# A change to a kernel

A Trainium2 kernel in raw Bass. Each change is traced through the code before it is run; then its result is given, and at the end why.

## The inputs

From the reference program:

~~~python
D_MODEL = 1024
BATCH = 1
SEQ = 512
DEPTH = 1
EXPAND = 2
D_MIX = EXPAND * D_MODEL
HEAD_DIM = 64
D_SSM = D_MIX // 2
D_ATT = D_MIX - D_SSM
H_SSM = D_SSM // HEAD_DIM
H_ATT = D_ATT // HEAD_DIM
SSM_GROUPS = 2
SSM_HPG = H_SSM // SSM_GROUPS
D_STATE = 128
CONV_K = 4
CONV_DIM = D_SSM + 2 * SSM_GROUPS * D_STATE
SSD_CHUNK = 128
DT_MIN = 0.001
DT_MAX = 0.1
ATT_BLOCK = 128
N_EXPERT_GROUPS = 4
EXPERTS_PER_GROUP = 8
N_EXPERTS = N_EXPERT_GROUPS * EXPERTS_PER_GROUP
D_EXPERT = D_MODEL // 4
TOP_K_IN_GROUP = 2
EPS = 1e-6
OFF_Z = 0
OFF_XBC = OFF_Z + D_SSM
OFF_DT = OFF_XBC + CONV_DIM
OFF_Q = OFF_DT + H_SSM
OFF_K = OFF_Q + D_ATT
OFF_V = OFF_K + D_ATT
OFF_F = OFF_V + D_ATT
IN_COLS = OFF_F + H_ATT
kernel_name = "hybrid_ssd_fox_hmoe"
_drawn_inputs = setup_inputs
def setup_inputs(seed: int = 0) -> dict:
    key = jax.random.key(seed)
    ks = jax.random.split(key, 24)
    f32 = jnp.float32
    nrm = lambda k, shp, sc: (jax.random.normal(k, shp, f32) * sc).astype(f32)
    gain = lambda k, shp: 1.0 + 0.05 * jax.random.normal(k, shp, f32)
    dt0 = jnp.exp(jax.random.uniform(ks[5], (DEPTH, H_SSM), f32, np.log(DT_MIN), np.log(DT_MAX)))
    return {
        "x": jax.random.normal(ks[0], (BATCH, SEQ, D_MODEL), f32),
        "norm_mix_w": gain(ks[1], (DEPTH, D_MODEL)),
        "w_in": nrm(ks[2], (DEPTH, D_MODEL, IN_COLS), D_MODEL ** -0.5),
        "conv_w": nrm(ks[3], (DEPTH, CONV_K, CONV_DIM), CONV_K ** -0.5),
        "conv_b": nrm(ks[4], (DEPTH, CONV_DIM), 0.01),
        "dt_bias": dt0 + jnp.log(-jnp.expm1(-dt0)),
        "a_log": jnp.log(jax.random.uniform(ks[6], (DEPTH, H_SSM), f32, 1.0, 16.0)),
        "d_skip": gain(ks[7], (DEPTH, H_SSM)),
        "ssm_norm_w": gain(ks[8], (DEPTH, D_SSM)),
        "q_norm_w": gain(ks[9], (DEPTH, HEAD_DIM)),
        "k_norm_w": gain(ks[10], (DEPTH, HEAD_DIM)),
        "fox_f_bias": 3.0 + 0.5 * jax.random.normal(ks[11], (DEPTH, H_ATT), f32),
        "att_out_norm_w": gain(ks[12], (DEPTH, D_ATT)),
        "w_out": nrm(ks[13], (DEPTH, D_MIX, D_MODEL), D_MIX ** -0.5),
        "norm_ffn_w": gain(ks[14], (DEPTH, D_MODEL)),
        "w_router_group": nrm(ks[15], (DEPTH, D_MODEL, N_EXPERT_GROUPS), D_MODEL ** -0.5),
        "b_router_group": nrm(ks[16], (DEPTH, N_EXPERT_GROUPS), 0.01),
        "w_router_expert": nrm(ks[17], (DEPTH, D_MODEL, N_EXPERTS), D_MODEL ** -0.5),
        "b_router_expert": nrm(ks[18], (DEPTH, N_EXPERTS), 0.01),
        "w_expert_gate": nrm(ks[19], (DEPTH, N_EXPERTS, D_MODEL, D_EXPERT), D_MODEL ** -0.5),
        "w_expert_up": nrm(ks[20], (DEPTH, N_EXPERTS, D_MODEL, D_EXPERT), D_MODEL ** -0.5),
        "w_expert_down": nrm(ks[21], (DEPTH, N_EXPERTS, D_EXPERT, D_MODEL), D_EXPERT ** -0.5),
    }
def setup_inputs(seed=0):
    import zlib
    import numpy as np
    out = dict(_drawn_inputs(seed))
    spreads = {}
    factors = {'conv_b': 4.764, 'b_router_group': 7.827, 'b_router_expert': 6.448}
    for name, (base, spread) in spreads.items():
        noise = np.random.default_rng([zlib.crc32(name.encode()), seed]).standard_normal(out[name].shape)
        drawn = base * np.exp(spread * noise) if base else spread * noise
        out[name] = __import__('jax').numpy.asarray(drawn.astype(out[name].dtype))
    for name, factor in factors.items():
        out[name] = (out[name] * factor).astype(out[name].dtype)
    return out
~~~

## The kernel

This version passes the check below. Parts that the changes do not touch are left out, as marked.

~~~python
from contextlib import ExitStack
import concourse.bass as bass
from concourse import mybir
ALU = mybir.AluOpType
ACT = mybir.ActivationFunctionType
AX = mybir.AxisListType.X
F32 = mybir.dt.float32
F32R = mybir.dt.float32r
BF16 = mybir.dt.bfloat16
I32 = mybir.dt.int32
P = 128
D = 1024
T = 512
TC = T // P
KC = D // P
H = 16
HD = 64
# ... lines 18 to 25 left out
NG, NEG = 4, 8
NE = NG * NEG
DE = 256
EPS = 1e-6
MASKED = -1e30
CAP = 64
NPAIR = NE // 2
# ... lines 33 to 36 left out
BLK = 512
RAW = 6
HL = 10
# ... lines 40 to 43 left out
N_Z, N_XBC, N_QK, N_V, N_SO, N_AO, N_END = 0, 8, 20, 36, 44, 52, 60
# ... lines 45 to 50 left out
NSTEP = NU // 2
def attention_steps(n, k):
    first, end = ((max(0, i) * NSTEP + 53) // 54 for i in ((n - N_SO) * KC + k, (n - N_SO) * KC + k + 1))
    return range(min(first, NSTEP), min(end, NSTEP))
CV_MIX, CV_SSM, CV_ATT, CV_TAP, CV_CB, CV_Q, CV_K, CV_FFN, CV_N = 0, 8, 16, 24, 72, 84, 85, 86, 94
def hybrid_layer(nc, x, norm_mix_w, w_in, conv_w, conv_b, dt_bias, a_log, d_skip, ssm_norm_w, q_norm_w, k_norm_w,
# ... lines 57 to 60 left out
    slots_dram = nc.dram_tensor("slots", [T * NE, 4], I32).ap()
    slots_by_pos = slots_dram.rearrange("(s e) w -> s (e w)", e=NE)
    with ExitStack() as ctx:
# ... lines 64 to 75 left out
        def sem(name):
            if name not in sems:
                sems[name] = ctx.enter_context(nc.semaphore(name))
            return sems[name]
# ... lines 80 to 89 left out
        m.update(overlay("region_s", 51,
                         [("hTl", [P, KC, T], F32R), ("Btm", [P, TC, 256], F32), ("BC", [P, 4, T], F32),
                          ("up", [P, 2, T + 3], F32), ("acc", [P, 2, T], F32), ("xs", [P, 2, T], F32)],
                         [("pad_x", [P, 33 * 256], F32), ("xTl", [P, KC, T], F32R)],
                         [("pad_s", [P, 28 * 256], F32), ("dec", [P, 2, BLK], F32), ("M", [P, 2, BLK], F32), ("Xs", [P, DS], F32),
                          ("Hst", [P, DS], F32), ("y", [P, DS], F32), ("yo", [P, BLK], F32), ("cbs", [P, 256], F32)],
                         [("pad_y", [P, 16 * 256], F32), ("syTh", [P, KC, T], F32R), ("syTl", [P, KC, T], F32R)],
                         [("ayTl", [P, KC, T], F32R)],
                         [("gu2", [P, 2, 2, KC, DE], F32), ("dn2", [P, 2, 2, D], F32)]))
        m.update(overlay("region_t", 14,
                         [("sq", [P, BLK], F32), ("qn", [P, 2, BLK], F32), ("slot_init", [P, 512], I32),
                          ("wdtf", [P, KC, 32], F32), ("cb3", [P, TC, 96], BF16), ("vecs", [CV_N, P], F32)]
# ... lines 102 to 114 stand in the diff
        m.update(overlay("region_z", 16, [("zs", [P, TC, D], F32)], [("dn3", [P, 2, 2, D], F32)]))
        zs = m["zs"]
        ident, tri, stri, ones = (sb(n, [P, P]) for n in ("ident", "tri", "stri", "ones"))
        ident_b, mask_ssd, mask_att = (sb(n, [P, P], BF16) for n in ("ident_b", "mask_ssd", "mask_att"))
        hsel = sb("hsel", [96, 32], BF16)
        crow = sb("crow", [96, T], BF16)
# ... lines 121 to 125 left out
        rbias = sb("rbias", [P, NG + NE])
        sp, lf, cum, tot = (sb(n, [P, TC, 32]) for n in ("sp", "lf", "cum", "tot"))
# ... lines 128 to 132 left out
        fss, fln, rf = (sb(n, [P, 4]) for n in ("fss", "fln", "rf"))
        m.update(overlay("region_m", 1, [(n, [P, 16, 8], F32) for n in ("qss", "qr")], [(n, [P, NU], F32) for n in ("nmax", "rsum", "rinv")]))
        qss, qr, nmax, rsum, rinv = (m[n] for n in ("qss", "qr", "nmax", "rsum", "rinv"))
        iota = sb("iota", [P, CAP])
        tok = sb("tok", [P, TC])
        tok_off = sb("tok_off", [P, 2, TC])
        wpk = sb("wpk", [P, KC])
# ... lines 140 to 146 stand in the diff
        pay = sb("pay", [P, 2, TC, 4], I32)
        most = sb("most", [P, 1])
        most_i = sb("most_i", [P, 1], I32)
        slot_rows, slot_scale = m["slot_rows"], m["slot_scale"]
        slot = m["slot"]
        spare = sb("spare", [1, 1])
        ps = [ctx.enter_context(nc.psum_tensor(f"bank{i}", [P, 512], F32)) for i in range(8)]
        raw, wh, wl = m["raw"], m["wh"], m["wl"]
        xin, hTf, hTh, hTl, xTh, xTl = m["xin"], m["hTf"], m["hTh"], m["hTl"], m["xTh"], m["xTl"]
        dtfT = m["qn"][:, 0, 0:T // 2]
# ... lines 157 to 159 left out
        Pe, PT, yTf = m["Pe"], m["PT"], m["yTf"]
        ayTh, ayTl, ysq, ysum = m["ayTh"], m["ayTl"], m["ysq"], m["ysum"]
# ... lines 162 to 169 stand in the diff
            return ap.unsqueeze(len(ap.shape)).broadcast_to(list(shape))
        def slot_source(i):
# ... lines 172 to 180 left out
        def pass_read(eng, n):
            if n < N_XBC:
                eng.wait_ge(sem("z_silu"), n - N_Z + 1)
            elif n < N_QK:
                eng.wait_ge(sem("up_copied"), n - N_XBC + 1)
            elif n < N_V:
                eng.wait_ge(sem("qk_scaled"), n - N_QK + 1)
            elif n < N_SO:
                eng.wait_ge(sem("v_copied"), n - N_V + 1)
            else:
                eng.wait_ge(sem("residual_added"), n - N_SO + 1)
# ... lines 192 to 211 left out
        def chunk_banks(c):
            return (ps[2], ps[3]) if c % 2 == 0 else (ps[5], ps[6])
        def output_low(eng, k):
            low_part(eng, "yT", k, m["syTl"][:, k, :], yTf[:, k % 2, :], m["syTh"][:, k, :])
        def slots_after(n):
            b, j = divmod(n, 4)
            first = b * KC + HL
# ... lines 219 to 228 left out
        def t_read(eng, i):
            if i < T_X:
                eng.wait_ge(sem("x_mixed"), 2 * TC)
            elif i < T_QK:
                eng.wait_ge(sem("x_rows"), i - T_X + 1)
            elif i < T_SY:
                eng.wait_ge(sem("qkT_stored"), i - T_QK + 1)
            elif i < T_P:
                eng.wait_ge(sem("yT_scaled"), i - T_SY + 1)
            else:
                pt_stored(eng, i - T_P)
        def x2T_stored(eng, n):
            eng.wait_ge(sem("x2T_front"), n)
            eng.wait_ge(sem("x2T_back"), n)
        def pt_stored(eng, v):
            eng.wait_ge(sem("pt_stored_act" if v % 2 == 0 else "pt_stored_dve"), v // 2 + 1)
# ... lines 245 to 251 stand in the diff
            sp.dma_start(raw[:, i % RAW, :], slot_source(i)).then_inc(sem(f"raw_in{i % RAW}"), 16)
        def gate_up_in(eng, p, r4):
            if isinstance(p, int):
                if p < NPAIR - 1:
                    eng.wait_ge(sem(f"gu_in{p % NGU}"), 64 * (p // NGU + 1))
                return m[f"gu{p % NGU}"]
            b = r4 % 2
            eng.wait_ge(sem(f"gu_in{b}"), (p - b) * 32 + 64 * (len(range(b, NPAIR - 1, NGU)) + 1 - NPAIR // 2))
            return m[f"gu{b}"]
        def down_in(eng, p, r4):
            if isinstance(p, int):
                eng.wait_ge(sem(f"dn_in{p % NDN}"), 32 * (p // NDN + 1))
                return m[f"dn{p % NDN}"]
            b = r4 % 2
            eng.wait_ge(sem(f"dn_in{b}"), (p - b) * 16 + 32 * (len(range(b, NPAIR, NDN)) + 1 - NPAIR // 2))
            return m[f"dn{b}"]
        def load_gate_up(sp, p, b, wrap=False, parts=(0, 1, 2, 3)):
# ... lines 269 to 275 left out
        def load_last_gate_up(sp):
            p = NPAIR - 1
            for part in range(2):
                rows = slice(part * KC // 2, (part + 1) * KC // 2)
# ... lines 280 to 283 left out
        def load_down(sp, p, b, wrap=False):
            e = p % NPAIR if wrap else p
            for half in range(2):
                src = w_expert_down[0][bass.ds(e + half * NPAIR, 1)].rearrange("e (p k) n -> p (e k n)", p=P)
                sp.dma_start(m[f"dn{b}"][:, half, :, :].rearrange("p k n -> p (k n)"), src).then_inc(sem(f"dn_in{b}"), 16)
# ... lines 289 to 295 stand in the diff
        block = ctx.enter_context(nc.Block())
        @block.sync
        def _(sp):
# ... lines 299 to 317 left out
            def load_router():
                sp.dma_start(rbias[:, 0:NG], b_router_group[0].partition_broadcast(P)).then_inc(sem("small_in"), 16)
# ... lines 320 to 344 left out
            sp.dma_start(zs[:, :, :], x.rearrange("(c p) d -> p c d", p=P)).then_inc(sem("residual_in"), 16)
# ... lines 346 to 354 left out
            for c in range(TC):
                sp.wait_ge(sem("residual_added"), 12 + c + 1)
# ... lines 357 to 362 stand in the diff
            sp.wait_ge(sem("x2_out"), 16 * TC)
            sp.wait_ge(sem("out_stored"), 16 * TC)
            sp.wait_ge(sem("f_squared"), TC)
            sp.wait_ge(sem("x2_transposed"), 2 * TC)
# ... lines 367 to 369 left out
            for p in range(4, NPAIR + 1):
# ... lines 371 to 377 left out
                elif p < NPAIR:
# ... lines 379 to 385 stand in the diff
                    for b in range(2):
# ... lines 387 to 396 left out
        def _(pool):
            count = [0]
            def step():
                count[0] += 1
                return count[0]
# ... lines 402 to 482 left out
            def sum_squares(hp):
                pool.wait_ge(sem("ay_squared"), hp + 1)
                if hp:
                    pool.wait_ge(sem("ay_summed"), hp)
                    pool.tensor_tensor(ysum[:], ysum[:], ysq[:], ALU.add).then_inc(sem("ay_summed"), 1)
# ... lines 488 to 490 left out
            pool.tensor_tensor(wr[:], wr[:], over(cvec[:, CV_FFN:CV_FFN + KC], P, KC, NG + NE), ALU.mult).then_inc(sem("wr_scaled"), 1)
# ... lines 492 to 501 left out
            lows(KC * 13 + HL, NSLOT)
            pool.wait_ge(sem("f_rstd"), TC)
            for k in range(2):
# ... lines 505 to 514 stand in the diff
                pool.wait_ge(sem("slots_cleared"), 16)
                pool.wait_ge(sem("payload_ready"), 1)
                for k in range(2):
                    for c in range(TC):
                        pool.indirect_dma_start(
                            out=slots_dram[:, :], out_offset=bass.IndirectOffsetOnAxis(ap=dest_i[:, k, c:c + 1], axis=0),
                            in_=pay[:, k, c, :], in_offset=None).then_inc(sem("slots_moved"), 16)
                pool.wait_ge(sem("slots_moved"), 16 * (2 * TC))
            def held(n):
                pool.wait_ge(sem("pool_seq"), n + count[0])
                pool.tensor_tensor(spare[0:1, 0:1], ones[0:1, 0:1], ones[0:1, 0:1], ALU.mult).then_inc(sem("pool_seq"), 1)
            def gather(p):
# ... lines 527 to 529 left out
                pool.indirect_dma_start(out=m["xg"][:, j, :], out_offset=None, in_=x2_dram[:, :],
                                        in_offset=bass.IndirectOffsetOnAxis(ap=slot_rows[:, p:p + 1], axis=0),
                                        bounds_check=T - 1, oob_is_err=False).then_inc(sem(f"xg_in{j}"), 16)
# ... lines 533 to 558 left out
            def scatter_more(p, r4, n):
# ... lines 560 to 564 left out
                pool.indirect_dma_start(out=out[:, :], out_offset=bass.IndirectOffsetOnAxis(ap=slot[:, r4, 1:2], axis=0),
                                        in_=m["yrow"][:, j, :], in_offset=None, bounds_check=T - 1, oob_is_err=False,
                                        compute_op=ALU.add).then_inc(sem(f"rows_out{j}"), 16)
# ... lines 568 to 573 left out
            for p in range(NPAIR):
                if p + 4 < NPAIR:
                    gather(p + 4)
# ... lines 577 to 583 stand in the diff
                        for j in range(2):
                            gather_more(it * 4 + (r4 + j), r4 + j, it * 12 + (3 * r4 + 2 * j - 3 * NPAIR), (it // (NPAIR // 4)) * CAP)
# ... lines 586 to 590 left out
        def _(act):
# ... lines 592 to 597 left out
            def high(i):
# ... lines 599 to 601 left out
                act.activation(wh[:, i % HL, :], raw[:, i % RAW, :], ACT.Copy).then_inc(sem("w_high"), 1)
# ... lines 603 to 653 left out
            def silu_x(f):
                act.wait_ge(sem("conv_done"), f + 1)
                if f < 8:
                    if f >= 2:
                        act.wait_ge(sem("x_transposed"), f - 1)
                    dst = xs[:, f % 2, :]
                else:
                    dst = BC[:, f - 8, :]
# ... lines 662 to 685 left out
            def qk_store(i):
                act.wait_ge(sem("qk_transposed"), i + 1)
                b, c = (i // 4) % 2, i % 4
                dst = (qT if i < 8 else kT)[:, 4 * b:4 * b + 4, c * P:(c + 1) * P]
# ... lines 690 to 729 left out
            def p_exp(v):
# ... lines 731 to 734 left out
                act.activation(Pe[:, v % 3, 0:n], ps[4 + v % 3][:, 0:n], ACT.Exp, bias=nmax[:, v:v + 1],
                               accum_out=rsum[:, v:v + 1]).then_inc(sem("p_exp"), 1)
# ... lines 737 to 790 left out
            def x2T_store(c):
                act.wait_ge(sem("x2_transposed"), 2 * c + 1)
                if c >= 2:
                    act.wait_ge(sem("logits_done"), c - 1)
                act.activation(x2T[:, c % 2, 0:4, :].rearrange("p k t -> p (k t)"), chunk_banks(c)[0][:], ACT.Copy)\
# ... lines 796 to 802 stand in the diff
                    x2T_store(c)
            act.wait_ge(sem("router_exponents"), 1)
            act.activation(gex[:], gex[:], ACT.Exp).then_inc(sem("router_exps"), 1)
            act.wait_ge(sem("router_exponents"), 2)
            act.activation(e2, e2, ACT.Exp).then_inc(sem("router_exps"), 1)
# ... lines 808 to 819 left out
            def rows_scale(p, j, gates):
# ... lines 821 to 823 left out
                act.activation(m["yrow"][:, j, 0:BLK], ps[6][:], ACT.Copy, scale=gates).then_inc(sem("y_scaled_act"), 1)
# ... lines 825 to 829 left out
            act.wait_ge(sem("scales_in_slots"), 1)
# ... lines 831 to 842 left out
        def _(pe):
# ... lines 844 to 913 left out
            def small_sums():
                pe.wait_ge(sem("dtf_copied"), 2)
                for c in range(TC):
                    at = slice(c // 2 * HD, c // 2 * HD + 32)
# ... lines 918 to 920 left out
            def small_cums():
# ... lines 922 to 924 left out
                flat = lf[:].rearrange("p c h -> p (c h)")
# ... lines 926 to 955 left out
            def seg(c, w):
# ... lines 957 to 959 left out
                for h in range(4 * w, 4 * w + 4):
                    dst = ps[5 + w % 2][:, (h % 4) * P:(h % 4 + 1) * P]
# ... lines 962 to 964 left out
            def diag(c, w):
# ... lines 966 to 972 left out
                for h in range(4 * w, 4 * w + 4):
                    at = (h % 8) * HD
# ... lines 975 to 1105 left out
            def x2_transpose(c):
                pe.wait_ge(sem("residual_added"), 12 + c + 1)
                if c >= 2:
                    x2T_stored(pe, c - 1)
                for k in range(KC):
                    last = pe.transpose(chunk_banks(c)[k // 4][:, k % 4 * P:(k % 4 + 1) * P], zs[:, c, k * P:(k + 1) * P], ident[:])
                    if k % 4 == 3:
# ... lines 1113 to 1133 stand in the diff
                        last = pe.matmul(ps[4][:, c:c + 1], ysum[:, c * P:(c + 1) * P], ones[:, 0:1], start=True, stop=True)
# ... lines 1135 to 1155 stand in the diff
                pe.wait_ge(sem(f"xg_in{j}"), (p - j) * 8 + 16)
                if not isinstance(p, int) or p >= 1:
# ... lines 1158 to 1185 left out
            def down(p, r4):
# ... lines 1187 to 1192 left out
                for nb in range(2):
                    for q in range(2):
                        for half in range(2):
                            r = slice(half * CAP, (half + 1) * CAP)
                            at = q * P + half * CAP
# ... lines 1198 to 1219 left out
        def _(dve):
            count = [0]
            def step():
                count[0] += 1
                return count[0]
            dve.memset(eps[:], EPS).then_inc(sem("eps_set"), 1)
            dve.wait_ge(sem("eps_set"), 1)
            dve.memset(up[:, :, 0:3], 0.0).then_inc(sem("dve_seq"), 1)
            dve.wait_ge(sem("dve_seq"), step())
# ... lines 1229 to 1240 left out
            dve.tensor_copy(cvec[:, 0:KC], ps[7][:, 0:KC]).then_inc(sem("dve_seq"), 1)
            dve.wait_ge(sem("dve_seq"), step())
# ... lines 1243 to 1278 left out
            for half in range(2):
                at = slice(half * HD, half * HD + 32)
                dve.tensor_copy(dtfT[at, :], ps[5][at, 0:T // 2]).then_inc(sem("dtf_copied"), 1)
            dve.wait_ge(sem("cvec_done"), 2)
            dve.tensor_copy(cvec[:, KC:], ps[4][:, KC:CV_N]).then_inc(sem("dve_seq"), 1)
            dve.wait_ge(sem("dve_seq"), step())
            dve.scalar_tensor_tensor(out=qkw[:], in0=cvec[:, CV_Q:CV_Q + 1], scalar=HD ** -0.5, in1=cvec[:, CV_K:CV_K + 1],
                                     op0=ALU.mult, op1=ALU.mult).then_inc(sem("dve_seq"), 1)
            dve.wait_ge(sem("dve_seq"), step())
# ... lines 1288 to 1291 left out
                                  brow[:].unsqueeze(1).broadcast_to([P, 2, 32]), ALU.add).then_inc(sem("dve_seq"), 1)
                last = step()
            dve.wait_ge(sem("dve_seq"), last)
            dve.tensor_scalar(u[:, :, H:], u[:, :, H:], -1.0, None, ALU.mult).then_inc(sem("dve_seq"), 1)
            dve.wait_ge(sem("dve_seq"), step())
# ... lines 1297 to 1302 left out
            dve.reciprocal(rw[:], w1[:]).then_inc(sem("dve_seq"), 1)
            dve.wait_ge(sem("dve_seq"), step())
            dve.scalar_tensor_tensor(out=cor[:], in0=w1[:], scalar=-1.0, in1=ew[:], op0=ALU.add, op1=ALU.subtract)\
                .then_inc(sem("dve_seq"), 1)
            dve.wait_ge(sem("dve_seq"), step())
            dve.tensor_tensor(cor[:], cor[:], rw[:], ALU.mult).then_inc(sem("dve_seq"), 1)
            dve.wait_ge(sem("dve_seq"), step())
            dve.wait_ge(sem("dt_acts"), 3)
            dve.tensor_tensor(sp[:], ab[:], cor[:], ALU.subtract).then_inc(sem("dve_seq"), 1)
            dve.wait_ge(sem("dve_seq"), step())
            dve.scalar_tensor_tensor(out=sp[:], in0=u[:], scalar=0.0, in1=sp[:], op0=ALU.max, op1=ALU.add)\
                .then_inc(sem("dve_seq"), 1)
            dve.wait_ge(sem("dve_seq"), step())
# ... lines 1316 to 1318 left out
                .then_inc(sem("dve_seq"), 1)
            dve.wait_ge(sem("dve_seq"), step())
# ... lines 1321 to 1325 left out
            dve.tensor_copy(cum[:], ps[7][:, 0:P].rearrange("p (c h) -> p c h", c=TC)).then_inc(sem("dve_seq"), 1)
            dve.wait_ge(sem("dve_seq"), step())
            dve.tensor_copy(tot[:], ps[7][:, P:2 * P].rearrange("p (c h) -> p c h", c=TC)).then_inc(sem("dve_seq"), 1)
            dve.wait_ge(sem("dve_seq"), step())
            for c in range(TC - 1):
                dve.tensor_tensor(cum[:, c + 1:, H:], cum[:, c + 1:, H:],
                                  tot[:, c:c + 1, H:].broadcast_to([P, TC - 1 - c, H]), ALU.add).then_inc(sem("dve_seq"), 1)
                dve.wait_ge(sem("dve_seq"), step())
            dve.tensor_scalar(cum[:, :, H:], cum[:, :, H:], -1.0, None, ALU.mult).then_inc(sem("dve_seq"), 1)
            dve.wait_ge(sem("dve_seq"), step())
            dve.tensor_scalar(ncum[:], cum[:, :, 0:H], -1.0, None, ALU.mult).then_inc(sem("dve_seq"), 1)
            dve.wait_ge(sem("dve_seq"), step())
            dve.tensor_tensor(res[:, :, 0:H], tot[:, :, 0:H], cum[:, :, 0:H], ALU.subtract).then_inc(sem("ends_known"), 1)
            dve.wait_ge(sem("ends_known"), 1)
            dve.tensor_copy(cb3[:, :, 0:32], cum[:]).then_inc(sem("dve_seq"), 1)
            dve.wait_ge(sem("dve_seq"), step())
            dve.tensor_tensor(u[:], cum[:], cb3[:, :, 0:32], ALU.subtract).then_inc(sem("dve_seq"), 1)
            dve.wait_ge(sem("dve_seq"), step())
            dve.tensor_copy(cb3[:, :, 32:64], u[:]).then_inc(sem("dve_seq"), 1)
            dve.wait_ge(sem("dve_seq"), step())
            dve.tensor_tensor(u[:], u[:], cb3[:, :, 32:64], ALU.subtract).then_inc(sem("dve_seq"), 1)
            dve.wait_ge(sem("dve_seq"), step())
# ... lines 1348 to 1352 left out
            def conv(f):
# ... lines 1354 to 1359 left out
                    .then_inc(sem("dve_seq"), 1)
                dve.wait_ge(sem("dve_seq"), step())
                for t in (2, 1, 0):
                    ins = dve.scalar_tensor_tensor(out=a, in0=up[:, f % 2, t:t + T], scalar=tap[t], in1=a, op0=ALU.mult, op1=ALU.add)
                    if t:
                        ins.then_inc(sem("dve_seq"), 1)
                        dve.wait_ge(sem("dve_seq"), step())
                ins.then_inc(sem("conv_done"), 1)
            def x_rows(f):
                dve.wait_ge(sem("x_transposed"), f + 1)
                dst = X[:, :, f * P:(f + 1) * P] if f < 8 else Btm[:, :, (f - 8) * P:(f - 7) * P]
# ... lines 1371 to 1423 left out
                        .then_inc(sem("dve_seq"), 1)
                    dve.wait_ge(sem("dve_seq"), step())
# ... lines 1426 to 1455 left out
            def add_residual(i):
                n = N_SO + i
                dve.wait_ge(sem("pass_done"), n + 1)
                r = rs_s if i < 8 else rs_a
                dst = zs[:, i % 4, (i // 4 % 2) * BLK:(i // 4 % 2 + 1) * BLK]
                dve.scalar_tensor_tensor(out=dst, in0=ps[n % 2][:], scalar=r[:, i % 4:i % 4 + 1], in1=dst, op0=ALU.mult, op1=ALU.add)\
                    .then_inc(sem("residual_added"), 1)
# ... lines 1463 to 1469 left out
                dve.reciprocal(rinv[:, pair], rsum[:, pair]).then_inc(sem("dve_seq"), 1)
                dve.wait_ge(sem("dve_seq"), step())
# ... lines 1472 to 1499 left out
            for n in range(N_SO, N_AO):
# ... lines 1501 to 1518 left out
                add_residual(n - N_SO)
            dve.wait_ge(sem("ya_rstd"), 1)
            dve.wait_ge(sem("small_in"), 16 * 7)
# ... lines 1522 to 1621 stand in the diff
            def tokens_copy(p, j):
# ... lines 1623 to 1625 left out
                dve.tensor_tensor(m["xgT"][:, j, 4:8, :], ps[3][:].rearrange("p (k t) -> p k t", k=4), over(wpk[:, 4:8], P, 4, P), ALU.mult)\
# ... lines 1627 to 1638 left out
            def rows_scale(p, j, gates):
# ... lines 1640 to 1642 left out
                dve.tensor_scalar(m["yrow"][:, j, BLK:], ps[7][:], gates, None, ALU.mult).then_inc(sem("y_scaled_dve"), 1)
# ... lines 1644 to 1679 left out
~~~

## The check

Each version is built for the chip and then run in the instruction-level simulator with its race detector on. The run must end, and the outputs must be finite and agree with the reference within bounds. A version can fail by a data race, a semaphore race, a deadlock, NaN or inf, wrong values, a read of memory that it has not written, or a refusal by the build. The simulator fills memory that was never written with NaN and refuses most reads of bytes that still belong to an earlier tile.

## Change 1, to the kernel above

~~~diff
--- before.py
+++ after.py
@@ -102,13 +102,11 @@
                          + [(n, [P, TC, 32], F32) for n in ("u", "ab", "ew", "w1", "rw", "cor", "res")],
                          [("Pe", [P, 3, T], F32), ("PT", [P, 2, T], F32), ("yTf", [P, 2, T], F32)],
                          [("pad_p", [P, 5, T], F32), ("ysq", [P, T], F32), ("ysum", [P, T], F32)],
-                         [("pad_f", [P, 5, T], F32), ("x_squares", [P, D], F32)],
-                         [("x2T", [P, 2, KC, P], F32), ("lg", [P, TC, NG + NE], F32)],
-                         [("pick", [P, 2 * TC, CAP], F32), ("vals", [P, 2 * TC, 3, NE], F32), ("gsel", [P, TC, NG, NEG], F32)],
-                         [("pad_r", [P, 5, T], F32), ("E12", [P, 2, TC, NE], F32), ("t12", [P, 2, TC, NE], F32),
-                          ("occ", [P, TC, NE], F32)]
-                         + [(n, [P, TC, NEG], F32) for n in ("sel", "sel2", "oh", "t8")]
-                         + [("per_token", [P, 11, TC], F32), ("goh", [P, TC, NG], F32), ("gex", [P, TC, NG], F32)],
+                         [("x2T", [P, 2, KC, P], F32), ("lg", [P, TC, NG + NE], F32), ("pick_tok01", [P, 2, 2, CAP], F32)],
+                         [("pick_tok23", [P, 2, 2, CAP], F32), ("pad_k", [P, 256], F32), ("pick", [P, 2 * TC, CAP], F32),
+                          ("vals", [P, 2 * TC, 2, NE], F32)],
+                         [("pad_r", [P, 5, T], F32), ("per_token", [P, 11, TC], F32), ("goh", [P, TC, NG], F32), ("gex", [P, TC, NG], F32),
+                          ("desc", [P, NE], F32), ("E12", [P, 2, TC, NE], F32), ("t12", [P, 2, TC, NE], F32), ("occ", [P, TC, NE], F32)],
                          [("sg", [P, DE], F32), ("hid", [P, DE], F32), ("hidT", [P, 2, DE], F32), ("yrow", [P, 2, D], F32),
                           ("slot_rows", [P, NPAIR], I32), ("slot_scale", [P, 2, NPAIR], F32), ("slot", [P, 4, 4], I32)],
                          ))
@@ -140,7 +138,7 @@
         wr = sb("wr", [P, KC, NG + NE])
         x2T, pick, vals = m["x2T"], m["pick"], m["vals"]
         inv, gi, gm, zg, pg, m1, i1, m2, i2, e2, e21 = (m["per_token"][:, i, :] for i in range(11))
-        goh, gex = m["goh"], m["gex"]
+        goh, gex, desc = m["goh"], m["gex"], m["desc"]
         eid = sb("eid", [P, 2, TC])
         place = sb("place", [P, 2, TC])
         dest_i = sb("dest_i", [P, 2, TC], I32)
@@ -162,8 +160,7 @@
         V = X
         wdtf, cb3, vecs, u, ab, ew, w1, rw, cor, res = (
             m[n] for n in ("wdtf", "cb3", "vecs", "u", "ab", "ew", "w1", "rw", "cor", "res"))
-        lg, gsel, sel, sel2, oh, t8 = (m[n] for n in ("lg", "gsel", "sel", "sel2", "oh", "t8"))
-        E12, t12, occ = (m[n] for n in ("E12", "t12", "occ"))
+        lg, E12, t12, occ = (m[n] for n in ("lg", "E12", "t12", "occ"))
         def heads(ap, n=HD):
             return ap.rearrange("p (h d) -> p h d", d=n)
         def over(ap, *shape):
@@ -245,7 +242,14 @@
         def tbank(i):
             return ps[2 + i % 2]
         def logit_bank(c):
-            return ps[(4, 7, 0, 1)[c]]
+            return ps[0 if c == 2 else 4]
+        def rank_columns(c):
+            return ps[6][:, 0:NE] if c == TC - 1 else ps[7][:, c * NE:(c + 1) * NE]
+        def pick_tok(c):
+            return m["pick_tok01" if c < 2 else "pick_tok23"][:, c % 2]
+        def square_sink(c):
+            first = HL - 2 if c == TC - 1 else 0
+            return wl[:, first:first + 2, :].rearrange("p s d -> p (s d)")
         def load_weight_slot(sp, i):
             if i >= RAW:
                 low_made(sp, "w", i - RAW)
@@ -289,7 +293,7 @@
         def more_experts(eng, expert):
             eng.wait_ge(sem("most_known"), 1)
             over_cap = eng.value_load(most_i[0:1, 0:1])
-            with eng.If(over_cap > CAP):
+            with eng.If(over_cap > 0):
                 with eng.Fori(NPAIR // 4, ROUNDS * NPAIR // 4) as it:
                     for r in range(4):
                         expert(it * 4 + r, r)
@@ -357,6 +361,7 @@
                 sp.dma_start(x2_dram[c * P:(c + 1) * P, :], zs[:, c, :]).then_inc(sem("x2_out"), 16)
                 sp.dma_start(out[c * P:(c + 1) * P, :], zs[:, c, :]).then_inc(sem("out_stored"), 16)
             sp.wait_ge(sem("pass_done"), N_END)
+            sp.wait_ge(sem("f_squared"), TC - 1)
             load_gate_up(sp, 1, 1)
             sp.wait_ge(sem("xg_in0"), 16)
             load_gate_up(sp, 2, 2, parts=(0, 1))
@@ -379,7 +384,7 @@
                     load_last_gate_up(sp)
             sp.wait_ge(sem("most_known"), 1)
             over_cap = sp.value_load(most_i[0:1, 0:1])
-            with sp.If(over_cap > CAP):
+            with sp.If(over_cap > 0):
                 sp.wait_ge(sem("gate_up_done"), NPAIR)
                 sp.wait_ge(sem("down_done"), NPAIR)
                 with sp.Fori(NPAIR // 2, ROUNDS * NPAIR // 2) as it:
@@ -505,10 +510,8 @@
                 pool.tensor_copy(pay[:, k, :, 3].bitcast(F32), rf[:]).then_inc(sem("pool_seq"), 1)
                 pool.wait_ge(sem("pool_seq"), step())
             flat12 = E12[:].rearrange("p k c e -> p (k c) e")
-            pool.wait_ge(sem("occupied"), 1)
-            pool.tensor_tensor(vals[:, :, 0, :], flat12, over(tok_off[:].rearrange("p k c -> p (k c)"), P, 2 * TC, NE), ALU.mult)\
-                .then_inc(sem("vals_pool"), 1)
-            pool.tensor_tensor(vals[:, :, 2, :], flat12, over(pay[:, :, :, 3].bitcast(F32).rearrange("p k c -> p (k c)"), P, 2 * TC, NE),
+            pool.wait_ge(sem("occupied"), TC)
+            pool.tensor_tensor(vals[:, :, 1, :], flat12, over(pay[:, :, :, 3].bitcast(F32).rearrange("p k c -> p (k c)"), P, 2 * TC, NE),
                                ALU.mult).then_inc(sem("vals_pool"), 1)
             pool.wait_ge(sem("x2_out"), 16 * TC)
             def slots_to_dram():
@@ -577,7 +580,7 @@
                 scatter(p)
             pool.wait_ge(sem("most_known"), 1)
             over_cap = pool.value_load(most_i[0:1, 0:1])
-            with pool.If(over_cap > CAP):
+            with pool.If(over_cap > 0):
                 slots_to_dram()
                 with pool.Fori(NPAIR // 4, ROUNDS * NPAIR // 4) as it:
                     for r4 in (0, 2):
@@ -796,7 +799,9 @@
                     .then_inc(sem("x2T_front"), 1)
             for c in range(TC):
                 act.wait_ge(sem("residual_added"), 12 + c + 1)
-                act.activation(m["x_squares"][:], zs[:, c, :], ACT.Square, accum_out=fss[:, c:c + 1]).then_inc(sem("f_squared"), 1)
+                if c == TC - 1:
+                    x2T_store(c)
+                act.activation(square_sink(c), zs[:, c, :], ACT.Square, accum_out=fss[:, c:c + 1]).then_inc(sem("f_squared"), 1)
                 act.wait_ge(sem("f_squared"), c + 1)
                 rstd(fss[:, c:c + 1], fln[:, c:c + 1], rf[:, c:c + 1], "f", D)
                 if c < TC - 1:
@@ -1113,21 +1118,45 @@
                         last.then_inc(sem("x2_transposed"), 1)
             def router(c):
                 pe.wait_ge(sem("x2T_front"), c + 1)
+                if c % 2:
+                    pe.wait_ge(sem("occupied"), c // 2 + 1)
                 for k in range(KC):
                     if k == KC // 2:
                         pe.wait_ge(sem("x2T_back"), c + 1)
                     last = pe.matmul(logit_bank(c)[:, 0:NG + NE], x2T[:, c % 2, k, :], wr[:, k, :],
                                      start=(k == 0), stop=(k == KC - 1))
                 last.then_inc(sem("logits_done"), 1)
+            def ranks(c):
+                pe.wait_ge(sem("occupied"), c + 1)
+                if 0 < c < TC - 1:
+                    pe.wait_ge(sem("placed"), c)
+                last = pe.matmul(rank_columns(c), stri[:], occ[:, c, :], start=(c == 0), stop=True, skip_group_check=True)
+                for later in range(c + 1, TC - 1):
+                    last = pe.matmul(rank_columns(later), ones[:], occ[:, c, :], start=False, stop=False, skip_group_check=True)
+                last.then_inc(sem("ranks_done"), 1)
+            def last_rank_from(c):
+                pe.matmul(rank_columns(TC - 1), ones[:], occ[:, c, :], start=(c == 0), stop=False, skip_group_check=True)
+            def slot_tokens(c):
+                pe.wait_ge(sem("picked"), c + 1)
+                for k in range(2):
+                    for half in range(2):
+                        last = pe.matmul(ps[5][half * CAP:(half + 1) * CAP, 0:NPAIR], pick_tok(c)[:, k, :],
+                                         E12[:, k, c, half * NPAIR:(half + 1) * NPAIR], start=(c == 0 and k == 0), stop=(c == TC - 1 and k == 1))
+                return last
             for n in range(N_AO, N_END):
+                c = n - N_END + TC - 1
                 for k in range(KC):
                     pass_tile(n, k)
-                    if n > N_END - TC and k == KC // 2 - 1:
-                        x2_transpose(n - N_END + TC - 1)
-                if n == N_END - TC + 1:
-                    pe.wait_ge(sem("wr_scaled"), 1)
-                if n > N_END - TC:
-                    router(n - N_END + TC - 1)
+                    if c >= 0 and k == 1:
+                        x2_transpose(c)
+                    if c >= 0 and k == 5:
+                        if c == 0:
+                            pe.wait_ge(sem("wr_scaled"), 1)
+                        router(c)
+                    if c == 2 and k == 6:
+                        ranks(1)
+                if c == 1:
+                    ranks(0)
                 if n == N_AO:
                     pe.wait_ge(sem("ay_summed"), NHP)
                     for c in range(TC):
@@ -1135,21 +1164,23 @@
                     last.then_inc(sem("ay_sums"), 1)
             x2_transpose(TC - 1)
             router(TC - 1)
-            pe.wait_ge(sem("occupied"), 1)
-            flat = occ[:].rearrange("p c e -> p (c e)")
-            last = pe.matmul(ps[7][:, 0:P], stri[:], flat, start=True, stop=True)
-            for c in range(1, TC):
-                last = pe.matmul(ps[7][:, c * NE:P], ones[:], flat[:, 0:P - c * NE], start=False, stop=True,
-                                 skip_group_check=True)
+            last_rank_from(0)
+            last_rank_from(1)
+            ranks(2)
+            last_rank_from(2)
+            slot_tokens(0)
+            slot_tokens(1)
+            ranks(3)
+            slot_tokens(2)
+            slot_tokens(3).then_inc(sem("slots_done"), 1)
+            for c in range(TC):
+                last = pe.matmul(ps[6][:, 2 * NE:3 * NE], ones[:], occ[:, c, :], start=(c == 0), stop=(c == TC - 1))
             last.then_inc(sem("ranks_done"), 1)
-            for c in range(TC):
-                last = pe.matmul(ps[6][:, 0:NE], ones[:], occ[:, c, :], start=(c == 0), stop=(c == TC - 1))
-            last.then_inc(sem("ranks_done"), 1)
-            pe.wait_ge(sem("picked"), 1)
-            pe.wait_ge(sem("vals_pool"), 2)
+            pe.wait_ge(sem("vals_dve"), 1)
+            pe.wait_ge(sem("vals_pool"), 1)
             for i in range(2 * TC):
                 for half in range(2):
-                    last = pe.matmul(ps[5][half * CAP:(half + 1) * CAP, 0:3 * NPAIR].rearrange("p (w e) -> p w e", w=3), pick[:, i, :],
+                    last = pe.matmul(ps[0][half * CAP:(half + 1) * CAP, 0:2 * NPAIR].rearrange("p (w e) -> p w e", w=2), pick[:, i, :],
                                      vals[:, i, :, half * NPAIR:(half + 1) * NPAIR], start=(i == 0), stop=(i == 2 * TC - 1))
             last.then_inc(sem("slots_done"), 1)
             def tokens_transpose(p, j):
@@ -1522,100 +1553,103 @@
             def x2T_store(c):
                 if c >= 2:
                     dve.wait_ge(sem("logits_done"), c - 1)
-                if c == TC - 1:
-                    dve.wait_ge(sem("x2_transposed"), 2 * c + 1)
-                    dve.tensor_copy(x2T[:, c % 2, 0:4, :].rearrange("p k t -> p (k t)"), chunk_banks(c)[0][:]).then_inc(sem("x2T_front"), 1)
                 dve.wait_ge(sem("x2_transposed"), 2 * c + 2)
                 dve.tensor_copy(x2T[:, c % 2, 4:8, :].rearrange("p k t -> p (k t)"), chunk_banks(c)[1][:]).then_inc(sem("x2T_back"), 1)
-            def logits(c):
+            def done(ins):
+                ins.then_inc(sem("dve_seq"), 1)
+                dve.wait_ge(sem("dve_seq"), step())
+            def first_max(vals, top, at, key, n):
+                done(dve.tensor_reduce(top, vals, AX, ALU.max))
+                done(dve.scalar_tensor_tensor(out=key, in0=vals, scalar=top, in1=desc[:, 0:n], op0=ALU.is_ge, op1=ALU.mult))
+                done(dve.tensor_reduce(at, key, AX, ALU.max))
+            def route_group(c):
+                at = slice(c, c + 1)
                 dve.wait_ge(sem("logits_done"), c + 1)
                 dve.wait_ge(sem("f_rstd"), c + 1)
-                dve.scalar_tensor_tensor(out=lg[:, c, :], in0=logit_bank(c)[:, 0:NG + NE], scalar=rf[:, c:c + 1],
-                                         in1=rbias[:], op0=ALU.mult, op1=ALU.add).then_inc(sem("dve_seq"), 1)
-                step()
-            for i in range(8, 16):
-                if i >= 13:
-                    x2T_store(i - 13)
+                done(dve.scalar_tensor_tensor(out=lg[:, c, :], in0=logit_bank(c)[:, 0:NG + NE], scalar=rf[:, at],
+                                              in1=rbias[:], op0=ALU.mult, op1=ALU.add))
+                first_max(lg[:, c, 0:NG], gm[:, at], gi[:, at], goh[:, c, :], NG)
+                done(dve.tensor_scalar(goh[:, c, :], desc[:, 0:NG], gi[:, at], MASKED, ALU.not_equal, ALU.mult))
+                done(dve.tensor_tensor(t12[:, 0, c, :].rearrange("p (g e) -> p g e", g=NG), lg[:, c, NG:].rearrange("p (g e) -> p g e", g=NG),
+                                       over(goh[:, c, :], P, NG, NEG), ALU.add))
+            def route_first(c):
+                at = slice(c, c + 1)
+                first_max(t12[:, 0, c, :], m1[:, at], i1[:, at], t12[:, 1, c, :], NE)
+                done(dve.tensor_scalar(E12[:, 0, c, :], desc[:], i1[:, at], None, ALU.is_equal))
+            def route_second(c):
+                at = slice(c, c + 1)
+                done(dve.scalar_tensor_tensor(out=t12[:, 0, c, :], in0=E12[:, 0, c, :], scalar=MASKED, in1=t12[:, 0, c, :],
+                                              op0=ALU.mult, op1=ALU.add))
+                first_max(t12[:, 0, c, :], m2[:, at], i2[:, at], t12[:, 1, c, :], NE)
+                done(dve.tensor_scalar(E12[:, 1, c, :], desc[:], i2[:, at], None, ALU.is_equal))
+                dve.tensor_tensor(occ[:, c, :], E12[:, 0, c, :], E12[:, 1, c, :], ALU.add).then_inc(sem("occupied"), 1)
+            def places(c):
+                dve.wait_ge(sem("ranks_done"), c + 1)
+                dve.tensor_tensor(t12[:, :, c, :], E12[:, :, c, :], over_heads(rank_columns(c)), ALU.mult).then_inc(sem("placed"), 1)
+                dve.wait_ge(sem("placed"), c + 1)
+                done(dve.tensor_reduce(place[:, :, c], t12[:, :, c, :], AX, ALU.add))
+            def over_heads(ap):
+                return ap.unsqueeze(1).broadcast_to([P, 2, NE])
+            def pick_tokens(c):
+                for k in range(2):
+                    last = dve.tensor_scalar(pick_tok(c)[:, k, :], iota[:], place[:, k, c:c + 1], tok_off[:, 0, c:c + 1], ALU.is_equal, ALU.mult)
+                last.then_inc(sem("picked"), 1)
+            done(dve.tensor_scalar(desc[:], iota[:, 0:NE], -1.0, float(NE), ALU.mult, ALU.add))
+            for i in range(8, 13):
                 add_residual(i)
                 lows_after(N_SO + i)
-            for c in range(TC - 1):
-                logits(c)
-            x2T_store(TC - 1)
-            logits(TC - 1)
-            dve.wait_ge(sem("dve_seq"), count[0])
-            def first_max(vals, top, at, tmp, n):
-                dve.tensor_reduce(top, vals, AX, ALU.max).then_inc(sem("dve_seq"), 1)
-                dve.wait_ge(sem("dve_seq"), step())
-                dve.tensor_tensor(tmp, vals, over(top, P, TC, n), ALU.is_lt).then_inc(sem("dve_seq"), 1)
-                dve.wait_ge(sem("dve_seq"), step())
-                dve.scalar_tensor_tensor(out=tmp, in0=tmp, scalar=float(NE), in1=iota[:, 0:n].unsqueeze(1).broadcast_to([P, TC, n]),
-                                         op0=ALU.mult, op1=ALU.add).then_inc(sem("dve_seq"), 1)
-                dve.wait_ge(sem("dve_seq"), step())
-                dve.tensor_reduce(at, tmp, AX, ALU.min).then_inc(sem("dve_seq"), 1)
-                dve.wait_ge(sem("dve_seq"), step())
-            def one_hot(dst, at, n):
-                dve.tensor_tensor(dst, iota[:, 0:n].unsqueeze(1).broadcast_to([P, TC, n]), over(at, P, TC, n), ALU.is_equal)\
-                    .then_inc(sem("dve_seq"), 1)
-                dve.wait_ge(sem("dve_seq"), step())
-            groups = lg[:, :, 0:NG]
-            first_max(groups, gm, gi, goh[:], NG)
-            dve.tensor_tensor(gex[:], groups, over(gm, P, TC, NG), ALU.subtract).then_inc(sem("router_exponents"), 1)
-            dve.wait_ge(sem("router_exponents"), 1)
-            one_hot(goh[:], gi, NG)
-            dve.tensor_tensor(gsel[:], lg[:, :, NG:].rearrange("p c (g e) -> p c g e", g=NG), over(goh[:], P, TC, NG, NEG), ALU.mult)\
-                .then_inc(sem("dve_seq"), 1)
-            dve.wait_ge(sem("dve_seq"), step())
-            dve.tensor_reduce(sel[:], gsel[:].rearrange("p c g e -> p c e g"), AX, ALU.add).then_inc(sem("dve_seq"), 1)
-            dve.wait_ge(sem("dve_seq"), step())
-            first_max(sel[:], m1, i1, t8[:], NEG)
-            one_hot(oh[:], i1, NEG)
-            dve.scalar_tensor_tensor(out=sel2[:], in0=oh[:], scalar=MASKED, in1=sel[:], op0=ALU.mult, op1=ALU.add)\
-                .then_inc(sem("dve_seq"), 1)
-            dve.wait_ge(sem("dve_seq"), step())
-            first_max(sel2[:], m2, i2, t8[:], NEG)
+            x2T_store(0)
+            route_group(0)
+            add_residual(13)
+            route_first(0)
+            route_second(0)
+            x2T_store(1)
+            route_group(1)
+            add_residual(14)
+            route_first(1)
+            x2T_store(2)
+            route_second(1)
+            places(0)
+            pick_tokens(0)
+            route_group(2)
+            places(1)
+            add_residual(15)
+            route_first(2)
+            pick_tokens(1)
+            x2T_store(3)
+            route_second(2)
+            route_group(3)
+            route_first(3)
+            route_second(3)
+            places(2)
+            pick_tokens(2)
+            places(3)
+            pick_tokens(3)
+            dve.tensor_tensor(gex[:], lg[:, :, 0:NG], over(gm, P, TC, NG), ALU.subtract).then_inc(sem("router_exponents"), 1)
             dve.tensor_tensor(e2, m2, m1, ALU.subtract).then_inc(sem("router_exponents"), 1)
-            for k, at in ((0, i1), (1, i2)):
-                dve.scalar_tensor_tensor(out=eid[:, k, :], in0=gi, scalar=float(NEG), in1=at, op0=ALU.mult, op1=ALU.add)\
-                    .then_inc(sem("dve_seq"), 1)
-                last = step()
-            dve.wait_ge(sem("dve_seq"), last)
-            dve.tensor_tensor(E12[:].rearrange("p k c e -> p (k c) e"), iota[:, 0:NE].unsqueeze(1).broadcast_to([P, 2 * TC, NE]),
-                              over(eid[:].rearrange("p k c -> p (k c)"), P, 2 * TC, NE), ALU.is_equal).then_inc(sem("dve_seq"), 1)
-            dve.wait_ge(sem("dve_seq"), step())
-            dve.tensor_tensor(occ[:], E12[:, 0], E12[:, 1], ALU.add).then_inc(sem("occupied"), 1)
-            dve.wait_ge(sem("router_exps"), 1)
-            dve.tensor_reduce(zg, gex[:], AX, ALU.add).then_inc(sem("dve_seq"), 1)
-            dve.wait_ge(sem("dve_seq"), step())
-            dve.reciprocal(pg, zg).then_inc(sem("dve_seq"), 1)
-            dve.wait_ge(sem("router_exps"), 2)
-            dve.tensor_scalar(e21, e2, 1.0, None, ALU.add).then_inc(sem("dve_seq"), 1)
-            step()
-            dve.wait_ge(sem("dve_seq"), step())
-            dve.reciprocal(inv, e21).then_inc(sem("dve_seq"), 1)
-            dve.wait_ge(sem("dve_seq"), step())
-            gates = pay[:, :, :, 2].bitcast(F32)
-            dve.tensor_tensor(gates[:, 0, :], inv, pg, ALU.mult).then_inc(sem("dve_seq"), 1)
-            dve.wait_ge(sem("dve_seq"), step())
-            dve.tensor_tensor(gates[:, 1, :], e2, gates[:, 0, :], ALU.mult).then_inc(sem("dve_seq"), 1)
-            dve.wait_ge(sem("dve_seq"), step())
-            dve.tensor_tensor(vals[:, :, 1, :], E12[:].rearrange("p k c e -> p (k c) e"), over(gates.rearrange("p k c -> p (k c)"), P, 2 * TC, NE),
-                              ALU.mult).then_inc(sem("dve_seq"), 1)
-            dve.wait_ge(sem("dve_seq"), step())
-            dve.wait_ge(sem("ranks_done"), 1)
-            dve.tensor_tensor(t12[:], E12[:], ps[7][:, 0:P].rearrange("p (c e) -> p c e", c=TC).unsqueeze(1)
-                              .broadcast_to([P, 2, TC, NE]), ALU.mult).then_inc(sem("dve_seq"), 1)
-            dve.wait_ge(sem("dve_seq"), step())
-            dve.tensor_reduce(place[:], t12[:], AX, ALU.add).then_inc(sem("dve_seq"), 1)
-            dve.wait_ge(sem("dve_seq"), step())
-            dve.tensor_tensor(pick[:], iota[:].unsqueeze(1).broadcast_to([P, 2 * TC, CAP]),
-                              over(place[:].rearrange("p k c -> p (k c)"), P, 2 * TC, CAP), ALU.is_equal).then_inc(sem("picked"), 1)
+            done(dve.tensor_tensor(pick[:], iota[:].unsqueeze(1).broadcast_to([P, 2 * TC, CAP]),
+                                   over(place[:].rearrange("p k c -> p (k c)"), P, 2 * TC, CAP), ALU.is_equal))
             dve.wait_ge(sem("slots_done"), 1)
             dve.tensor_scalar(slot_rows[:], ps[5][:, 0:NPAIR], float(NO_ROW), None, ALU.add).then_inc(sem("rows_known"), 1)
-            dve.tensor_copy(slot_scale[:].rearrange("p w e -> p (w e)"), ps[5][:, NPAIR:3 * NPAIR]).then_inc(sem("scales_in_slots"), 1)
+            for k, at in ((0, i1), (1, i2)):
+                dve.tensor_scalar(eid[:, k, :], at, -1.0, float(NE), ALU.mult, ALU.add).then_inc(sem("dve_seq"), 1)
+                step()
+            dve.wait_ge(sem("router_exps"), 2)
+            done(dve.tensor_reduce(zg, gex[:], AX, ALU.add))
+            done(dve.reciprocal(pg, zg))
+            done(dve.tensor_scalar(e21, e2, 1.0, None, ALU.add))
+            done(dve.reciprocal(inv, e21))
+            gates = pay[:, :, :, 2].bitcast(F32)
+            done(dve.tensor_tensor(gates[:, 0, :], inv, pg, ALU.mult))
+            done(dve.tensor_tensor(gates[:, 1, :], e2, gates[:, 0, :], ALU.mult))
+            dve.tensor_tensor(vals[:, :, 0, :], E12[:].rearrange("p k c e -> p (k c) e"), over(gates.rearrange("p k c -> p (k c)"), P, 2 * TC, NE),
+                              ALU.mult).then_inc(sem("vals_dve"), 1)
+            dve.wait_ge(sem("slots_done"), 2)
+            dve.tensor_copy(slot_scale[:].rearrange("p w e -> p (w e)"), ps[0][:, 0:2 * NPAIR]).then_inc(sem("scales_in_slots"), 1)
             dve.scalar_tensor_tensor(out=dest_i[:], in0=place[:], scalar=float(NE), in1=eid[:], op0=ALU.mult, op1=ALU.add)\
                 .then_inc(sem("payload_ready"), 1)
-            dve.wait_ge(sem("ranks_done"), 2)
-            dve.tensor_reduce(most[:], ps[6][:, 0:NE], AX, ALU.max).then_inc(sem("dve_seq"), 1)
+            dve.wait_ge(sem("ranks_done"), TC + 1)
+            dve.tensor_reduce(most[:], ps[6][:, 2 * NE:3 * NE], AX, ALU.max).then_inc(sem("dve_seq"), 1)
             dve.wait_ge(sem("dve_seq"), step())
             dve.tensor_copy(most_i[:], most[:]).then_inc(sem("most_known"), 1)
             dve.wait_ge(sem("scales_in_slots"), 1)
~~~

### Trace

1. The diff, in order.
 - region_t: `pad_f`, `x_squares`, `gsel`, `sel`, `sel2`, `oh` and `t8` go. `pick_tok01`, `pick_tok23` and `desc` arrive, and `vals` shrinks from 3 to 2 words.
 - Helpers: `logit_bank` becomes ps4, ps4, ps0, ps4; `rank_columns` lies in ps7 or ps6; `square_sink` lies in `wl`.
 - Three engine branches change from `> CAP` to `> 0`.
 - SP gains a wait on `f_squared` TC-1.
 - Pool drops the token product and waits `occupied` TC.
 - ACT stores the front of chunk 3 before squaring it.
 - PE interleaves `router` 0 to 2 and `ranks` 0 and 1 with the last passes; the slot tokens come after them.
 - DVE routes chunk by chunk with `desc` keys.

2. Layout of region_t in bytes, 14336 in all.
 - `x2T` 0–8192, `lg` to 8768, `pick_tok01` to 9792.
 - Next stage: `pick_tok23` 0–1024, pad to 2048, `pick` to 4096, `vals` to 6144.
 - After `pad_r` at 10240: `per_token` 176, `goh` 64, `gex` 64, `desc` 128, `E12` 10688–11712, `t12` to 12736, `occ` to 13248. It fits.
 - Does `desc` land on live `ysq`/`ysum` bytes? DVE writes it after `ya_rstd`, which follows `ay_sums`, itself after `ay_summed` NHP. Those readers are finished.

3. Does `pick_tok23` hit `x2T` buffer 0 while router(2) reads it? `pick_tokens(2)` follows `places(2)`, which waits `ranks_done` 3. PE issues ranks(2) after router(3), so the reads are over. `vals` covers buffer 1; Pool waits `occupied` 4, which follows `logits_done` 4. Ordered.

4. `slot_rows` at 12288 and `slot_scale` at 12352 fall inside `t12`. The last read of `t12` is the reduce in `places(3)`, earlier on DVE and waited by `done`. `yrow` (4096–12288) covers `E12` and `per_token`. ACT waits `scales_in_slots` first, and DVE scales rows after all its own routing reads. PE's and Pool's reads of `E12` precede `slots_done` 2. Closed.

5. Square sinks. The last block's weight slots are 112–119, modulo 10 giving 2–9. Slots 0 and 1 hold 110 and 111, whose last pass is n=55. ACT squares chunk 0 after `residual_added` 13, so pass 56 is done. Chunk 3 uses slots 8 and 9 after `residual_added` 16, after pass 59. `lows_after(57)` starts at 14*8+10=122, beyond 120, so dropping those calls removes no work. SP's load of `gu1` waits only three squares; whether `gu1` reaches `wl` slots 8 and 9 is in left-out overlay lines. No printed line shows an overlap.

6. Logit banks.
 - Router(1) reuses ps4 after `occupied` 1, which follows `route_group(0)`'s read.
 - Router(3) waits `occupied` 2.
 - Router(2) writes ps0 during n=59, whose accumulator is ps1. The earlier tenant, n=58, is read by `add_residual(14)`; `x2_transpose(2)` at k=1 waits `residual_added` 15. The read is complete.

7. Rank sums in ps7. ranks(0) has start=True on columns 0–31, then start=False on 32–63 and 64–95. The Trainium skill's PSUM page says `first_mm` clears bits over the whole bank and a later matmul overwrites where a bit is clear, so those columns begin fresh. ranks(1) adds stri·occ1 to columns 32–63 and ones·occ1 to 64–95; ranks(2) finishes 64–95. PE waits `placed` 1 and 2 before writing again, so DVE is never reading ps7 meanwhile.

8. ps6. Router(3) has waited `x2T_front` 4 and `x2T_back` 4 before `last_rank_from(0)` starts, so the transposes there are read. ranks(3) closes the sum over chunks 0–3. Could the count matmul, start=True in columns 64–95, meet `places(3)` reading the bank? It follows slot_tokens(3), which waits `picked` 4, after `places(3)`. Closed. Data in columns 0–31 are already consumed.

9. ps5 receives `slot_tokens` only after chunk 3 was stored; the halves start at partitions 0 and 64, separate quadrants, each with one start. ps0 receives the scales after route_group(2) read it. Pair 0 may be gathered before the scales are copied, but ACT waits `scales_in_slots` and DVE's token copy is later on its queue, so gate/up products wait behind them.

10. Deadlock trial, n=57 to 59.
 - DVE stores back 0; ACT stores front 0 after its square; router(0) yields `logits_done` 1, then `occupied` 1.
 - Residual 14 precedes transpose(1); router(1) follows; ranks(0) runs after n=58.
 - Residual 15 precedes transpose(2); DVE stores back 2, then emits `occupied` 2 and `placed` 1. ranks(1) at k=6 needs exactly these.
 - DVE's `places(1)` gets `ranks_done` 2 before `add_residual(15)` needs pass 60.
 - Last: transpose(3), router(3), ranks(2) with `occupied` 3 and `placed` 2, slot_tokens(0,1) with `picked` 2, ranks(3) with `occupied` 4. Each wait is fed by an earlier instruction.

11. Values. `desc` = 32 − index, so the max of the `is_ge`·`desc` key gives the first maximum. `goh` is 0 for the chosen group and −1e30 elsewhere. The second pick masks the first. `eid` = 32 − key recovers the expert, and place·32+eid is as before. Word 0 is the gate and word 1 is rstd, matching the old words 1 and 2. Token values are tok_off·one-hot, unchanged in sum.

12. `> 0` is always true, since some expert has a token, so SP, Pool and the other engines enter the extra rounds together. `slots_to_dram` waits `slots_cleared` and `payload_ready`; empty rows fail the bounds check and add nothing. That is extra work with the same sum. Most of the loop bodies are left out.

13. `iota` now reaches DVE after `ya_rstd`, and `tok_off` gains a DVE reader. `ya_rstd` carries Pool's order through `ay_summed`, and `logits_done` through `wr_scaled`. Where Pool fills these tiles is left out, so this stays open.

14. Counters: `vals_pool` 1, `vals_dve` 1, `slots_done` 2, `ranks_done` 5 and `placed` 4 each match their increments. `eid` adds two to `dve_seq` and two steps, and later `done` calls cover them before `dest_i`.

15. Weighing: no printed line yields a failure. The riskiest new access is the count matmul into ps6 beside `places(3)`, closed by `pe.wait_ge(sem("picked"), c + 1)`. Residual doubt rests on the forced rounds and the hidden fills. The forecast is a pass.

Verdict before the run: it passes the check (chance of passing: 70 in 100).

### Result

The version passed the check.

## Why change 1 passed

A near version failed with a data race:

~~~text
RaceCondition: Single-core race (core 0)
WRITE(slots) without proper synchronization with prior op WRITE(slots) that updates slots_moved to 16, but this WRITE only waited on slots_moved >= 0. Both are SDMA packets (numbered per (queue, engine) ring, over the whole run, in the order their producers registered them): prior is packet #33 on SWDGE queue 0 (qPoolDynamic) engine 3; current is packet #34 on SWDGE queue 0 (qPoolDynamic) engine 0: different SDMA engines of one queue, and nothing but a waited semaphore orders packets across engines. Remedy: wait the earlier DMA's semaphore before issuing the later one, or keep every packet of  [cut]
[cut]
~~~

From that version to this one:

~~~diff
--- before.py
+++ after.py
@@ -1133,5 +1133,5 @@
                 last = pe.matmul(rank_columns(c), stri[:], occ[:, c, :], start=(c == 0), stop=True, skip_group_check=True)
                 for later in range(c + 1, TC - 1):
-                    last = pe.matmul(rank_columns(later), ones[:], occ[:, c, :], start=(c == 0), stop=False, skip_group_check=True)
+                    last = pe.matmul(rank_columns(later), ones[:], occ[:, c, :], start=False, stop=False, skip_group_check=True)
                 last.then_inc(sem("ranks_done"), 1)
             def last_rank_from(c):
~~~

The likeliest break was the rank sums in ps7. `ranks(0)` writes columns 0–31 with start set, then columns 32–63 and 64–95 in the loop. The Trainium skill's PSUM page gives the deciding rule: a start matmul clears the written bits of the whole 2 KiB bank, and a later matmul without start overwrites where the bit is clear and adds where it is set. With `start=False` in the loop, both later ranges begin clear and are marked, so `ranks(1)` and `ranks(2)` add to them.

The near version has `start=(c == 0)` there. Its write to columns 64–95 clears the bits of 32–63, so the `stri` matmul of `ranks(1)` overwrites the chunk 0 counts. Chunk 1 places then begin at 0 and can repeat chunk 0's.

`dest_i` is `place` times 32 plus `eid`, so two tokens can name one row. `slots_to_dram`, which `> 0` always enters, issues eight scatters with no wait between them. The message reports this: two WRITEs to `slots` in packets #33 and #34, with `slots_moved >= 0` the only wait. The prior write takes `slots_moved` to 16, so it is the first scatter, chunk 0 with `k` 0; the later one is not named, and the ranks above point to chunk 1. In the passing version, distinct places make the rows distinct.

The trace in hindsight. Step 7 decided it: the whole-bank clear and "those columns begin fresh" is the rule that separates the two versions. Step 12 passed over the unwaited scatters of `slots_to_dram`, whose safety rests on the distinct ranks of step 7. Step 15 named the ps6 count matmul as riskiest; the near run points to ps7. Steps 5, 12 and 13 rested partly on left-out lines: the overlay behind `gu1`, the loop bodies, and where `iota` and `tok_off` are filled. The pass settles those doubts for the simulator, not for a chip.

To carry over. When partial sums for several column ranges of one PSUM bank and quadrant are open at the same time, check that only the first matmul issued there has start set. Then follow a lost count into the indices whose uniqueness keeps unwaited scatters apart.
